# A change to a kernel

A Trainium2 kernel in raw Bass. Each change is traced through the code before it is run; then its result is given, and at the end why.

## The inputs

From the reference program:

~~~python
D_MODEL = 1024
BATCH = 1
SEQ = 1024
DEPTH = 1
DEC_BATCH = 8
DEC_SEQ = 1
PAST_LEN = 8192
PAGE_SIZE = 128
HEAD_DIM = 64
DSA_GROUPS = ((128, 1), (512, 4), (2048, 16))
DSA_HG = 4
DSA_NG = len(DSA_GROUPS)
DSA_HEADS = DSA_HG * DSA_NG
DSA_OUT = DSA_HG * HEAD_DIM
MLA_HEADS = 8
MLA_NOPE = 64
MLA_ROPE = 32
MLA_V = 64
MLA_Q_LORA = 384
MLA_KV_LORA = 256
MLA_ROW = MLA_KV_LORA + MLA_ROPE
MLA_OUT = MLA_HEADS * MLA_V
MLA_SCALE = (MLA_NOPE + MLA_ROPE) ** -0.5
ROPE_THETA = 10000.0
MEM_TOKENS = 256
MEM_HEADS = 4
MEM_HEAD_DIM = 64
MEM_WIDTH = MEM_HEADS * MEM_HEAD_DIM
D_FF = 4 * D_MODEL
REL_BUCKETS = 32
REL_MAX_DIST = 2048
EPS = 1e-6
Q_BLOCK = 128
IN_SIZES = (DSA_HEADS * HEAD_DIM,) * 3 + (MLA_Q_LORA, MLA_KV_LORA, MLA_ROPE, D_MODEL, D_MODEL)
IN_WIDTH = sum(IN_SIZES)
kernel_name = 'hybrid_dilated_mla_memory_decoder_step'
~~~

The reference program's inputs, by name, type and shape:

~~~text
x_prompt: float32 [1, 1024, 1024]
x_sample: float32 [8, 1, 1024]
mem_prompt: float32 [1, 256, 1024]
cache_dsa_w128: float32 [1, 8, 128, 2, 4, 64]
cache_dsa_w512: float32 [1, 8, 512, 2, 4, 64]
cache_dsa_w2048: float32 [1, 8, 2048, 2, 4, 64]
cache_mla: float32 [1, 640, 128, 288]
cache_mem_kv: float32 [1, 8, 256, 2, 4, 64]
page_table: int32 [8, 64]
rel_bias: float32 [32, 12]
g_mix: float32 [1, 1024]
w_in: float32 [1, 1024, 5024]
g_q: float32 [1, 384]
w_uq: float32 [1, 384, 768]
g_kv: float32 [1, 256]
w_uk: float32 [1, 256, 8, 64]
w_uv: float32 [1, 256, 8, 64]
w_pa: float32 [1, 256, 1024]
w_pb: float32 [1, 512, 1024]
w_o: float32 [1, 1024, 1024]
g_cross: float32 [1, 1024]
g_mem: float32 [1, 1024]
w_cq: float32 [1, 1024, 256]
w_ckv: float32 [1, 1024, 512]
w_co: float32 [1, 256, 1024]
g_mlp: float32 [1, 1024]
w_up: float32 [1, 1024, 4096]
w_down: float32 [1, 4096, 1024]
g_final: float32 [1024]
~~~

## The kernel

This version passes the check below. Parts that the changes do not touch are left out, as marked.

~~~python
from contextlib import ExitStack
import numpy as np
import concourse.bass as bass
from concourse import mybir
F32 = mybir.dt.float32
F32R = mybir.dt.float32r
I32 = mybir.dt.int32
ALU = mybir.AluOpType
ACT = mybir.ActivationFunctionType
AX_X = mybir.AxisListType.X
P = 128
D = 1024
# ... lines 13 to 24 left out
HD = 64
TAPS = 128
GW = HG * HD
DSA_W = NG * GW
# ... lines 29 to 32 left out
H = 8
NOPE, ROPE, VD = 64, 32, 64
# ... lines 35 to 60 left out
        self.eng, self.sem, self.n = eng, sem, 0
# ... lines 62 to 74 left out
def class_tiles():
    units = []
    for g, (w, d) in enumerate(GROUPS):
# ... lines 78 to 87 left out
def stage_dsa(nc, ins, outs, dsa, top, sem, sb, ps, mats, ones, qkvT, oaT, obT, rel_scr, rec_scr, s_out,
              n_out, ident_n):
    units = class_tiles()
    NUN = len(units)
# ... lines 92 to 97 left out
    kvt = sb(smp, "s_kv_tile", [P, NG * NB, GW])
    kv_in = [sem(f"s_kv_in{f}") for f in range(2)]
    HB = NB // 2
    def load_taps(sp, f, which):
        for g, (w, d) in enumerate(GROUPS):
# ... lines 103 to 106 left out
    with nc.Block() as block:
# ... lines 108 to 119 left out
        def _(sp):
# ... lines 121 to 123 left out
            for g, (w, _d) in enumerate(GROUPS):
                for which in range(2):
                    sp.dma_start(outs[f"s_dsa_w{w}"][0, :, w - 1, which].rearrange("b h d -> b (h d)"),
                                 skv[:, 1 + which, g * GW:(g + 1) * GW]).then_inc(s_kept, 16)
    with ExitStack() as st:
        NK = 4
        ROWS = NB * HG
        prod = sb(st, "s_prod", [P, NG, GW])
# ... lines 132 to 146 left out
        with nc.Block() as block:
# ... lines 148 to 158 left out
            def _(pe):
# ... lines 160 to 184 left out
                last.then_inc(diag_spread, 1)
                pe.wait_ge(pd_ready, 1)
                pe.wait_ge(p_copied, 1)
                for c in range(2):
                    for g in range(NG):
                        nc.tensor.matmul(ps[:, 7, c * ROWS:(c + 1) * ROWS],
                                         skv[:, 2, g * GW + c * P:g * GW + (c + 1) * P], pd[:, g, :],
                                         start=(g == 0 and c == 0), stop=False, skip_group_check=True)
                for f in range(2):
                    pe.wait_ge(kv_in[f], 16 * 2 * NG)
                for c in range(2):
                    for b in range(NB):
                        for g in range(NG):
                            last = nc.tensor.matmul(ps[:, 7, c * ROWS + b * HG:c * ROWS + (b + 1) * HG],
                                                    kvt[:, g * NB + b, c * P:(c + 1) * P],
                                                    ptk[:, g, b * HG:(b + 1) * HG], start=False,
                                                    stop=(c == 1 and b == NB - 1 and g == NG - 1),
                                                    skip_group_check=True)
                last.then_inc(s_summed, 1)
            @block.scalar
            def _(act):
                act.wait_ge(maxed, 1)
                nc.scalar.activation(sfull[:].rearrange("p g n -> p (g n)"), sfull[:].rearrange("p g n -> p (g n)"),
                                     ACT.Exp, bias=stat[:, 1:2], accum_out=stat[:, 2:3]).then_inc(s_exp, 1)
            @block.vector
            def _(dve):
                link = Link(dve, own)
                link(nc.vector.tensor_tensor(qk[:], qkvT[:, Q0:Q0 + 2 * NG, SEQ:T], qkvT[:, K0:K0 + 2 * NG, SEQ:T],
                                             ALU.mult))
                for j in range(2 * NG):
                    last = nc.vector.tensor_tensor(
                        qkm[:, j], sub(qk[:, j, 0:1], [1, NB], [0, HG]),
                        sub(hm[:, (j % 2) * HG:(j % 2) * HG + 1], [0, NB], [1, HG]), ALU.mult)
                last.then_inc(masked, 1)
                for b in range(NB):
                    dve.wait_ge(q_spread, b + 1)
                    dve.wait_ge(kv_in[b // HB], 16 * NG)
                    nc.vector.tensor_tensor(prod[:], sub(kvt[:, b, 0:1], [NB * GW, NG], [1, GW]),
                                            sub(ps[:, 2 * (b % 2), 0:1], [GW, NG], [1, GW]), ALU.mult).then_inc(q_used, 1)
                    dve.wait_ge(q_used, b + 1)
                    nc.vector.tensor_reduce(sc[:, :, b, :], prod[:].rearrange("p g (h d) -> p g h d", h=HG),
                                            AX_X, ALU.add).then_inc(k_used, 1)
                    dve.wait_ge(k_used, b + 1)
                nc.vector.tensor_copy(stat[:, 3:4], ones[0:ROWS, 0:1]).then_inc(tapped, 1)
                dve.wait_ge(s_turned, 1)
                dve.wait_ge(bias_in, 16 * NB)
                nc.vector.scalar_tensor_tensor(out=sfull[:, :, 0:TAPS], in0=ps[0:ROWS, 4, 0:3 * P].rearrange("p (g n) -> p g n", g=NG),
                                               scalar=HD ** -0.5, in1=sbias[:, :, 0:TAPS], op0=ALU.mult, op1=ALU.add)
                link(nc.vector.scalar_tensor_tensor(out=sfull[:, :, TAPS:TAPS + 1],
                                                    in0=ps[0:ROWS, 4, 384:384 + NG].rearrange("p (g n) -> p g n", n=1),
                                                    scalar=HD ** -0.5, in1=sbias[:, :, TAPS:TAPS + 1], op0=ALU.mult, op1=ALU.add))
                link(nc.vector.tensor_reduce(stat[:, 0:1], sfull[:].rearrange("p g n -> p (g n)"), AX_X, ALU.max))
                nc.vector.tensor_scalar(stat[:, 1:2], stat[:, 0:1], -1.0, None, ALU.mult).then_inc(maxed, 1)
                dve.wait_ge(s_exp, 1)
                link(nc.vector.reciprocal(stat[:, 3:4], stat[:, 2:3]))
                nc.vector.tensor_scalar(sfull[:], sfull[:], stat[:, 3:4], None, ALU.mult).then_inc(normed, 1)
                dve.wait_ge(normed, 1)
                for g in range(NG):
                    last = nc.vector.tensor_scalar(pnew[:, g, :], mats[0:ROWS, C_E:C_E + NB], sfull[:, g, TAPS:TAPS + 1], None,
                                                   ALU.mult)
                last.then_inc(diag_made, 1)
                dve.wait_ge(p_turned, 1)
                nc.vector.tensor_copy(ptk[:].rearrange("p g n -> p (g n)"), ps[:, 5, 0:NG * ROWS]).then_inc(p_copied, 1)
                dve.wait_ge(diag_spread, 1)
                nc.vector.tensor_copy(pd[:].rearrange("p g n -> p (g n)"), ps[0:NB, 6, 0:NG * ROWS]).then_inc(pd_ready, 1)
                dve.wait_ge(s_summed, 1)
                for h in range(HG):
                    part = slice(HD * (h % 2), HD * (h % 2) + HD)
                    nc.vector.tensor_copy(oaT[part, h // 2, SEQ:T],
                                          sub(ps[part, 7, (h // 2) * ROWS + h:(h // 2) * ROWS + h + 1], [HG, NB]))
    smp.close()
    vtok = sb(dsa, "vtok", [P, NUN, GW])
    tabs = ExitStack()
    tab01 = sb(tabs, "tab01", [P, 2, HG, 2 * P])
    tab2 = sb(tabs, "tab2", [P, HG, P])
    sc = sb(tabs, "dsa_sc", [P, 2, HG, 2 * P])
    pt = obT[:].rearrange("p c t -> p (c t)")[:, 0:2 * HG * 2 * P].rearrange("p (s h k n) -> p s h k n", s=2, h=HG, k=2)
    tab_in, flipped = sem("tab_in"), sem("tab_flipped")
    def rel_rows(g, start, n):
        a = rel_scr[g * HG:g * HG + 1, start:start + 1]
# ... lines 265 to 271 stand in the diff
        kunits = [u for u, (g, i, *_r) in enumerate(units) if stored(g, i)]
        def rows_of(g, i, which):
            w, d = GROUPS[g]
            buf = outs[f"p_dsa_w{w}"][0, 0][:, which].rearrange("r h d -> r (h d)")
            if g == 0:
                return buf
            if g == 1:
                return buf.rearrange("(n r) f -> r n f", r=d)[i // 2]
            return buf.rearrange("(n r) f -> r n f", r=d // 2)[i]
        with nc.Block() as block:
            @block.tensor
            def _(pe):
                for u, (g, i, q, _prev, _d) in enumerate(units):
                    if u >= 2:
                        pe.wait_ge(copied, u - 1)
                    for c in range(2):
# ... lines 288 to 295 stand in the diff
                pe.wait_ge(tab_in, 16 * 3)
# ... lines 297 to 305 stand in the diff
                                         ps[:, 2 + 2 * g:4 + 2 * g, :].rearrange("p a n -> p (a n)"), ACT.Copy)
                act.wait_ge(flipped, 5)
# ... lines 308 to 320 stand in the diff
                    sp.dma_start(sc[:, g], rel_rows(g, 0, 2 * P)).then_inc(tab_in, 16)
                sp.dma_start(pt[:, 0, :, 0, :], rel_rows(3, P, P)).then_inc(tab_in, 16)
                for n, u in enumerate(kunits):
                    g, i = units[u][:2]
# ... lines 325 to 330 stand in the diff
    with ExitStack() as st:
        rec = sb(st, "dsa_rec", [P, 4, GW + 2 * HG])
        negm = sb(st, "dsa_negm", [P, 2, HG])
        scored, biased, own = sem("dsa_scored"), sem("dsa_biased"), sem("dsa_own")
        maxed, probs, turned = sem("dsa_maxed"), sem("dsa_probs"), sem("dsa_turned")
        pt_a, pt_v, summed, recd = sem("dsa_pt_a"), sem("dsa_pt_v"), sem("dsa_summed"), sem("dsa_recd")
        rec_out = [sem(f"rec_out{s}") for s in range(4)]
        with nc.Block() as block:
            @block.sync
            def _(sp):
                for u, (g, i, q, _prev, d) in enumerate(units):
                    sp.wait_ge(recd, u + 1)
                    if g == 0:
                        dst = rec_scr[i * P:(i + 1) * P, g, :]
                    elif g == 1:
                        dst = rec_scr[:, g, :].rearrange("(n r) f -> r n f", r=d)[i // 2, (i % 2) * P:(i % 2 + 1) * P]
                    else:
                        dst = rec_scr[:, g, :].rearrange("(n r) f -> r n f", r=d // 2)[i]
                    sp.dma_start(dst, rec[:, u % 4, :]).then_inc(rec_out[u % 4], 16)
                for s in range(4):
                    sp.wait_ge(rec_out[s], 16 * NUN // 4)
            @block.tensor
            def _(pe):
                def score(u):
                    g, i, (base, dims), prev, d = units[u]
                    if u >= 2:
                        pe.wait_ge(biased, u - 1)
                    kb, kd = (base - P * d, [[d, 2 * P]]) if prev else (base, dims)
                    n = 2 * P if prev else P
                    for h in range(HG):
                        part = slice(HD * (h % 2), HD * (h % 2) + HD)
                        last = nc.tensor.matmul(
                            ps[:, 2 * (u % 2) + h % 2, (h // 2) * 256:(h // 2) * 256 + n],
                            pick(Q0 + 2 * g + h // 2, part, base, dims),
                            pick(K0 + 2 * g + h // 2, part, kb, kd), start=True, stop=True)
                    last.then_inc(scored, 1)
                def turn(u):
                    prev = units[u][3]
                    pe.wait_ge(probs, u + 1)
                    if u >= 1:
                        pe.wait_ge(pt_a, u)
                        pe.wait_ge(pt_v, u)
                    for h in range(HG):
                        for kt in range(2 if prev else 1):
                            last = nc.tensor.transpose(ps[:, 4 + h // 2, (h % 2) * 256 + kt * P:(h % 2) * 256 + (kt + 1) * P],
                                                       sc[:, u % 2, h, kt * P:(kt + 1) * P], ident)
                    last.then_inc(turned, 1)
                def apply(u):
                    prev = units[u][3]
                    pe.wait_ge(pt_a, u + 1)
                    pe.wait_ge(pt_v, u + 1)
                    if u >= 2:
                        pe.wait_ge(recd, u - 1)
                    for h in range(HG):
                        nk = 2 if prev else 1
                        for kt in range(nk):
                            v = vtok[:, u - (nk - 1) + kt, h * HD:(h + 1) * HD]
                            last = nc.tensor.matmul(ps[:, 6 + u % 2, h * HD:(h + 1) * HD], pt[:, u % 2, h, kt, :], v,
                                                    start=(kt == 0), stop=(kt == nk - 1))
                    last.then_inc(summed, 1)
                score(0)
                for u in range(NUN + 1):
                    if u + 1 < NUN:
                        score(u + 1)
                    if u < NUN:
                        turn(u)
                    if u >= 1:
                        apply(u - 1)
            @block.scalar
            def _(act):
                def exps(u):
                    n = 2 * P if units[u][3] else P
                    act.wait_ge(maxed, u + 1)
                    for h in range(HG):
                        last = nc.scalar.activation(sc[:, u % 2, h, 0:n], sc[:, u % 2, h, 0:n], ACT.Exp,
                                                    bias=negm[:, u % 2, h:h + 1],
                                                    accum_out=rec[:, u % 4, GW + HG + h:GW + HG + h + 1])
                    last.then_inc(probs, 1)
                exps(0)
                for u in range(NUN):
                    if u + 1 < NUN:
                        exps(u + 1)
                    act.wait_ge(turned, u + 1)
# ... lines 414 to 416 left out
                    nc.scalar.activation(pt[:, u % 2, 2:4, 0:k, :],
                                         ps[:, 5, :].rearrange("p (h k n) -> p h k n", h=2, k=2)[:, :, 0:k, :],
                                         ACT.Copy).then_inc(pt_a, 1)
            @block.vector
            def _(dve):
                link = Link(dve, own)
                def front(u):
# ... lines 424 to 427 left out
                    if u >= 2:
                        dve.wait_ge(turned, u - 1)
# ... lines 430 to 438 left out
                    link(nc.vector.tensor_reduce(rec[:, u % 4, GW:GW + HG], sc[:, u % 2, :, 0:n], AX_X, ALU.max))
                    nc.vector.tensor_scalar(negm[:, u % 2, :], rec[:, u % 4, GW:GW + HG], -1.0, None,
                                            ALU.mult).then_inc(maxed, 1)
                front(0)
                for u in range(NUN + 1):
                    if u + 1 < NUN:
                        front(u + 1)
                    if u < NUN:
                        k = 2 if units[u][3] else 1
                        dve.wait_ge(turned, u + 1)
# ... lines 449 to 453 left out
                    if u >= 1:
                        dve.wait_ge(summed, u)
                        nc.vector.tensor_copy(rec[:, (u - 1) % 4, 0:GW], ps[:, 6 + (u - 1) % 2, 0:GW]).then_inc(recd, 1)
    tabs.close()
    with ExitStack() as st:
        RW = GW + 2 * HG
# ... lines 460 to 467 left out
        merged, turned = sem("mrg_merged"), sem("mrg_turned")
        with nc.Block() as block:
# ... lines 470 to 479 left out
            def _(dve):
# ... lines 481 to 483 left out
                def weights(f):
                    dve.wait_ge(rec_in[f], 16 * HT)
                    r = rt[:, f * HT:(f + 1) * HT]
                    link(nc.vector.tensor_reduce(mx[:, f], by_head(r[:, :, :, GW:GW + HG]), AX_X, ALU.max))
                    nc.vector.tensor_tensor(wt[:, f], r[:, :, :, GW:GW + HG],
                                            sub(mx[:, f, 0, 0:1], [HG, HT], [0, NG], [1, HG]), ALU.subtract).then_inc(shifted, 1)
                    dve.wait_ge(weighed, f + 1)
                    link(nc.vector.tensor_tensor(wl[:, f], wt[:, f], r[:, :, :, GW + HG:RW], ALU.mult))
# ... lines 492 to 495 left out
                def out_copy(t):
                    dve.wait_ge(turned, t + 1)
                    nc.vector.tensor_copy(oaT[:, :, t * P:(t + 1) * P],
                                          ps[:, t % 2, 0:GW].rearrange("p (c n) -> p c n", c=2))
                for t in range(QT):
# ... lines 501 to 505 left out
                    link(nc.vector.tensor_tensor(r[:, 0, 0:GW], r[:, 0, 0:GW], r[:, 1, 0:GW], ALU.add))
                    nc.vector.tensor_tensor(r[:, 0, 0:GW], r[:, 0, 0:GW], r[:, 2, 0:GW], ALU.add).then_inc(merged, 1)
# ... lines 508 to 511 left out
            def _(pe):
                for t in range(QT):
# ... lines 514 to 516 left out
                    last.then_inc(turned, 1)
def stage_mla(nc, ins, outs, top, sem, sb, ps, mats, ones, gq, gkv, latT, lat, obT, part_scr, s_copy, end_phase,
# ... lines 519 to 532 left out
    vtok = sb(mla, "mla_vtok", [P, QT, H * VD])
    wuk = sb(mla, "wuk", [P, 2, H // 2, 2 * NOPE])
    with ExitStack() as st:
# ... lines 536 to 557 left out
        projected, copied = sem("uq_projected"), sem("uq_copied")
# ... lines 559 to 563 left out
        with nc.Block() as block, nc.allow_non_contiguous_dma(reason="weights as they lie"):
# ... lines 565 to 578 left out
            def _(pe):
# ... lines 580 to 585 left out
                for c in range(H // 2 + 2):
                    if c >= 2:
                        pe.wait_ge(copied, c - 1)
# ... lines 589 to 593 left out
                pe.wait_ge(copied, H // 2 + 2)
# ... lines 595 to 627 left out
            def _(act):
                for c in range(H // 2 + 2):
                    act.wait_ge(projected, c + 1)
                    dst = qnT[:, c] if c < H // 2 else qraw[:, c - H // 2]
                    nc.scalar.activation(dst.rearrange("p (a t) -> p a t", a=NT), ps[:, 3 * (c % 2):3 * (c % 2) + 3, 0:TC],
                                         ACT.Copy).then_inc(copied, 1)
                for t in range(QT):
                    act.wait_ge(v_made, t + 1)
                    nc.scalar.activation(vtok[:, t, :], ps[:, 4 + t % 2, :], ACT.Copy).then_inc(v_copied, 1)
# ... lines 637 to 640 left out
            def _(dve):
# ... lines 642 to 645 left out
                dve.wait_ge(copied, H // 2 + 2)
# ... lines 647 to 671 left out
    with ExitStack() as st:
# ... lines 673 to 679 left out
        k_made, k_copied = sem("k_made"), sem("k_copied")
# ... lines 681 to 683 left out
        turned = [sem("mla_turned_lo"), sem("mla_turned_hi")]
# ... lines 685 to 689 left out
        def his(u):
            return sum(1 for _h, t in tiles[:u] if t >= 4)
        with nc.Block() as block:
            @block.sync
            def _(sp):
                sp.dma_start(table[:], ins["page_table"].rearrange("b n -> (b n)")[None, :]).then_inc(tab_in, 16)
                sp.wait_ge(tab_in, 16)
                for g, (w, _d) in enumerate(GROUPS):
# ... lines 698 to 702 left out
            def _(pe):
                def keys(h, half):
                    if 2 * h + half > 0:
                        pe.wait_ge(k_copied, 2 * h + half)
# ... lines 707 to 711 left out
                def score(u):
                    h, t = tiles[u]
                    if t == 0:
# ... lines 715 to 718 left out
                        pe.wait_ge(k_copied, 2 * h + 2)
# ... lines 720 to 728 left out
                def turn(u):
                    t = tiles[u][1]
                    pe.wait_ge(probs, u + 1)
                    for hi in range(t // 4 + 1):
                        done = his(u) if hi else u
                        if done:
                            pe.wait_ge(pt_copied[hi], done)
# ... lines 736 to 738 left out
                        last.then_inc(turned[hi], 1)
                def apply(u):
# ... lines 741 to 746 left out
                    for k in range(t + 1):
                        last = nc.tensor.matmul(ps[:, 6, 0:VD], pt[:, u % 2, k, :], vtok[:, k, h * VD:(h + 1) * VD],
# ... lines 749 to 753 left out
                for u, (h, t) in enumerate(tiles):
# ... lines 755 to 770 left out
            def _(act):
                def key_copy(h, half):
                    act.wait_ge(k_made, 2 * h + half + 1)
                    nc.scalar.activation(kh[0:NOPE, h % 2, half * 512:(half + 1) * 512], ps[0:NOPE, 7, :],
                                         ACT.Copy).then_inc(k_copied, 1)
                def exp(u):
                    n = (tiles[u][1] + 1) * P
                    act.wait_ge(maxed, u + 1)
                    if u >= 2:
                        act.wait_ge(turned[0], u - 1)
                        if his(u - 1):
                            act.wait_ge(turned[1], his(u - 1))
# ... lines 783 to 787 left out
                nc.scalar.activation(qh[0:NOPE, 0, :], qnT[0:NOPE, 0, 0:SEQ], ACT.Copy).then_inc(q0_set, 1)
                nc.scalar.activation(qh[NOPE:HR, 0, :], qrT[0:ROPE, 0, 0:SEQ], ACT.Copy).then_inc(q0_set, 1)
# ... lines 790 to 792 left out
                for u, (h, t) in enumerate(tiles):
                    if u + 1 < N_U:
                        exp(u + 1)
                    if t >= 4:
                        act.wait_ge(turned[1], his(u + 1))
                        if u >= 2:
                            act.wait_ge(applied, u - 1)
                        nc.scalar.activation(pt[:, u % 2, 4:t + 1, :].rearrange("p k n -> p (k n)"),
                                             ps[:, 5, 0:(t - 3) * P], ACT.Copy).then_inc(pt_copied[1], 1)
                    if t in (1, 3) and h + 1 < H:
                        key_copy(h + 1, t // 2)
                for t in range(1, QT, 2):
                    act.wait_ge(o_turned, t + 1)
                    nc.scalar.activation(obT[:, :, t * P:(t + 1) * P], ps[:, t % 4, :].rearrange("p (c n) -> p c n", c=4),
                                         ACT.Copy).then_inc(ob_copied[1], 1)
            @block.vector
            def _(dve):
# ... lines 810 to 831 left out
                for u, (h, t) in enumerate(tiles):
# ... lines 833 to 836 left out
                    dve.wait_ge(turned[0], u + 1)
# ... lines 838 to 870 left out
    with ExitStack() as st:
# ... lines 872 to 909 left out
        with nc.Block() as block:
# ... lines 911 to 1002 left out
            def _(act):
                def front(b, v, u):
# ... lines 1005 to 1010 left out
                    nc.scalar.activation(rc[:, s], rows[:, v, :, KL:ROW], ACT.Copy).then_inc(r_packed, 1)
                    if v == 0:
# ... lines 1013 to 1015 left out
                        nc.scalar.activation(q_now[:], src[0], ACT.Copy).then_inc(q_set, 1)
                        nc.scalar.activation(qr_now[:], src[1], ACT.Copy).then_inc(q_set, 1)
                    for g in (1, 3):
                        act.wait_ge(t_made[1], u * 2 + (g // 2 + 1))
                        nc.scalar.activation(rt[:, :, g * 512:(g + 1) * 512], ps[:, 2:4, :], ACT.Copy
# ... lines 1021 to 1064 left out
    with ExitStack() as st:
# ... lines 1066 to 1079 left out
        shifted, weighed, done, turned = sem("mm_shifted"), sem("mm_weighed"), sem("mm_done"), sem("mm_turned")
        copied, unlat = sem("mm_copied"), sem("mm_unlat")
        with nc.Block() as block:
# ... lines 1083 to 1093 left out
            def _(pe):
# ... lines 1095 to 1098 left out
                pe.wait_ge(done, 1)
                for c in range(2):
                    last = nc.tensor.transpose(ps[:, 1, c * BH:(c + 1) * BH], accm[:, c * P:(c + 1) * P], ident_n(BH))
                last.then_inc(turned, 1)
                pe.wait_ge(copied, 1)
# ... lines 1104 to 1113 left out
            def _(dve):
# ... lines 1115 to 1137 left out
                nc.vector.tensor_scalar(accm[:], accm[:], stat[:, 3:4], None, ALU.mult).then_inc(done, 1)
                dve.wait_ge(turned, 1)
                nc.vector.tensor_copy(olS[:].rearrange("p c n -> p (c n)"), ps[:, 1, 0:2 * BH]).then_inc(copied, 1)
# ... lines 1141 to 1146 left out
def stage_rest(nc, ins, outs, top, sem, sb, ps, mats, ones, eps, gains, oaT, obT, x_scr, xnl_scr, rstd_scr, s_out, n_out, ident_n,
# ... lines 1148 to 1202 left out
    with ExitStack() as mg:
# ... lines 1204 to 1208 left out
        with ExitStack() as st:
# ... lines 1210 to 1224 left out
            with nc.Block() as block:
                @block.sync
                def _(sp):
                    def step(i):
                        for j, (off, w, kc) in enumerate(((OFF_GA, w_pa, 2), (OFF_GB, w_pb, 4))):
# ... lines 1230 to 1278 left out
                def _(act):
                    def upper(i, j):
# ... lines 1281 to 1285 left out
                        nc.scalar.activation(wh[:, j], raw[:, j], ACT.Copy).then_inc(hi_made[j], 1)
# ... lines 1287 to 1328 left out
        with ExitStack() as st:
# ... lines 1330 to 1337 left out
            with nc.Block() as block:
# ... lines 1339 to 1357 left out
                def _(act):
# ... lines 1359 to 1363 left out
                    for k in range(2):
                        nc.scalar.activation(xnh[:, k], mT[:, k], ACT.Copy).then_inc(m_hi, 1)
                    for c in range(KD):
# ... lines 1367 to 1370 left out
                        nc.scalar.activation(wh[:, s], raw[:, s], ACT.Copy).then_inc(hi_made[s], 1)
                        if c == 0:
                            for k in range(2, KD):
                                nc.scalar.activation(xnh[:, k], mT[:, k], ACT.Copy).then_inc(m_hi, 1)
# ... lines 1375 to 1412 left out
    with ExitStack() as ca:
        xnT = sb(ca, "cross_xn", [P, KD, T])
        rstd = oaT[:, 1]
        W2 = 2 * GW
# ... lines 1417 to 1420 left out
        with ExitStack() as st:
# ... lines 1422 to 1425 left out
            wcq = sb(st, "w_cq_sb", [P, KD, GW])
            stat = sb(st, "mem_stat", [P, 3, MT])
            mem_in, w_in, wcq_in, own = sem("mem_in"), sem("cross_w_in"), sem("wcq_in"), sem("mem_own")
            squared, scaled, turned, copied = sem("mem_squared"), sem("mem_scaled"), sem("mem_turned"), sem("mem_copied")
            q_made, q_copied, kv_made, kv_copied = sem("cq_made"), sem("cq_copied"), sem("ckv_made"), sem("ckv_copied")
# ... lines 1431 to 1433 left out
            with nc.Block() as block:
                @block.sync
                def _(sp):
# ... lines 1437 to 1439 left out
                    sp.wait_ge(kv_copied, MT)
# ... lines 1441 to 1443 left out
                def _(act):
# ... lines 1445 to 1448 left out
                    for k in range(KD):
                        nc.scalar.activation(xnT[:, k], hT[:, k], ACT.Copy, scale=gains[:, 1, k:k + 1]).then_inc(x_scaled, 1)
# ... lines 1451 to 1457 left out
                def _(dve):
# ... lines 1459 to 1470 left out
                    for n in range(KD // 2):
                        dve.wait_ge(turned, n + 1)
# ... lines 1473 to 1475 left out
                        last.then_inc(copied, 1)
                    for t in range(MT):
                        dve.wait_ge(kv_made, t + 1)
                        nc.vector.tensor_copy(mkv[:, t], ps[:, 6 + t, :]).then_inc(kv_copied, 1)
# ... lines 1480 to 1482 left out
                def _(pe):
# ... lines 1484 to 1499 left out
                    for n in range(KD // 2):
                        if n >= 2:
                            pe.wait_ge(copied, n - 1)
# ... lines 1503 to 1506 left out
                        last.then_inc(turned, 1)
                    pe.wait_ge(copied, KD // 2)
# ... lines 1509 to 1514 left out
                    pe.wait_ge(kv_copied, MT)
# ... lines 1516 to 1522 left out
        with ExitStack() as st:
# ... lines 1524 to 1527 left out
            normed, turned, pt_a, pt_v = sem("ca_normed"), sem("ca_turned"), sem("ca_pt_a"), sem("ca_pt_v")
            summed, o_copied = sem("ca_summed"), sem("ca_o_copied")
            with nc.Block() as block:
# ... lines 1531 to 1535 left out
                def _(pe):
# ... lines 1537 to 1545 left out
                    def turn(u):
# ... lines 1547 to 1554 left out
                        last.then_inc(turned, 1)
                    def apply(u):
# ... lines 1557 to 1560 left out
                        for h in range(HG):
                            for k in range(MT):
                                last = nc.tensor.matmul(ps[0:HD, 6 + u % 2, h * P:(h + 1) * P],
                                                        mkv[:, k, GW + h * HD:GW + (h + 1) * HD], pt[:, u % 2, h, k, :],
# ... lines 1565 to 1575 left out
                def _(act):
                    def exps(u):
                        act.wait_ge(maxed, u + 1)
                        if u >= 2:
                            act.wait_ge(turned, u - 1)
# ... lines 1581 to 1587 left out
                    for u in range(QT):
                        if u + 1 < QT:
                            exps(u + 1)
                        act.wait_ge(turned, u + 1)
                        if u >= 2:
                            act.wait_ge(summed, u - 1)
                        nc.scalar.activation(pt[:, u % 2, 2:4].rearrange("p h k n -> p (h k n)"), ps[:, 5, :], ACT.Copy).then_inc(pt_a, 1)
                @block.vector
                def _(dve):
# ... lines 1597 to 1610 left out
                    for u in range(QT + 1):
                        if u + 1 < QT:
                            front(u + 1)
                        if u < QT:
                            dve.wait_ge(turned, u + 1)
# ... lines 1616 to 1627 left out
        with ExitStack() as st:
            ROWS = NB * HG
            qtok = sb(st, "cs_qtok", [NB, GW])
            prod = sb(st, "cs_prod", [P, 2, GW])
# ... lines 1632 to 1636 left out
            own, scored, turned, maxed = sem("cs_own"), sem("cs_scored"), sem("cs_turned"), sem("cs_maxed")
            probs, normed, p_turned, p_copied, summed = (sem("cs_probs"), sem("cs_normed"), sem("cs_p_turned"),
                                                         sem("cs_p_copied"), sem("cs_summed"))
            with nc.Block() as block:
                @block.tensor
                def _(pe):
# ... lines 1643 to 1646 left out
                    for b in range(NB):
                        if b >= 2:
                            pe.wait_ge(q_used, b - 1)
                        nc.tensor.matmul(ps[:, b % 2, 0:GW], sub(mats[0:NB, C_ID + b:C_ID + b + 1], [0, P]), qtok[:],
# ... lines 1651 to 1654 left out
                    last.then_inc(turned, 1)
# ... lines 1656 to 1660 left out
                    for c in range(2):
                        for b in range(NB):
                            for t in range(MT):
                                last = nc.tensor.matmul(ps[:, 5, c * ROWS + b * HG:c * ROWS + (b + 1) * HG],
                                                        kvt[:, b, t, GW + c * P:GW + (c + 1) * P],
# ... lines 1666 to 1673 left out
                def _(dve):
                    link = Link(dve, own)
                    dve.wait_ge(q_turned, 1)
                    nc.vector.tensor_copy(qtok[:], ps[0:NB, 4, 0:GW]).then_inc(q_tok, 1)
                    for b in range(NB):
                        dve.wait_ge(q_spread, b + 1)
                        dve.wait_ge(kv_in[b], 16)
                        for t in range(MT):
                            last = nc.vector.tensor_tensor(prod[:, t, :], kvt[:, b, t, 0:GW], ps[:, b % 2, 0:GW], ALU.mult)
# ... lines 1683 to 1686 left out
                    dve.wait_ge(turned, 1)
# ... lines 1688 to 1702 left out
    with ExitStack() as st:
# ... lines 1704 to 1720 left out
        with nc.Block() as block:
# ... lines 1722 to 1757 left out
            def _(act):
                def upper_x(lo, hi):
                    for k in range(lo, hi):
                        nc.scalar.activation(xnh[:, k], hT[:, k], ACT.Copy, scale=gains[:, 2, k:k + 1]).then_inc(x_upper, 1)
# ... lines 1762 to 1768 left out
                def step(i, last=False):
                    for j in range(2 * KD):
# ... lines 1771 to 1773 left out
                        nc.scalar.activation(wh[:, s], raw[:, s], ACT.Copy).then_inc(hi_made[s], 1)
# ... lines 1775 to 1778 left out
                        if 1 <= j <= KD:
                            at_least(act, squared, i * KD + j)
                            nc.scalar.activation(uh[:, j - 1], sq[:, 1 - s], ACT.Copy).then_inc(u_hi, 1)
# ... lines 1782 to 1857 left out
    with ExitStack() as st:
# ... lines 1859 to 1862 left out
        turned, copied = sem("y_turned"), sem("y_copied")
        y_out = [sem("y_out0"), sem("y_out1")]
        with nc.Block() as block:
            @block.tensor
            def _(pe):
# ... lines 1868 to 1872 left out
                for t in range(QT + 1):
                    n = P if t < QT else NB
                    if t >= 2:
                        pe.wait_ge(copied, t - 1)
# ... lines 1877 to 1879 left out
                    last.then_inc(turned, 1)
# ... lines 1881 to 1887 left out
            def _(dve):
# ... lines 1889 to 1893 left out
                for t in range(QT + 1):
                    n = P if t < QT else NB
                    dve.wait_ge(turned, t + 1)
                    if t >= 2:
                        dve.wait_ge(y_out[t % 2], 16 * (t // 2))
                    nc.vector.scalar_tensor_tensor(
                        out=y[0:n, t % 2, :].rearrange("p (a n) -> p a n", a=2),
                        in0=ps[0:n, 2 * (t % 2):2 * (t % 2) + 2, :], scalar=stat[0:n, 1, t:t + 1],
                        in1=gb[0:n].rearrange("p (a n) -> p a n", a=2), op0=ALU.mult, op1=ALU.mult).then_inc(copied, 1)
            @block.sync
            def _(sp):
                g = ins["g_final"][0:1]
                sp.dma_start(gb[:], bass.AP(tensor=g.tensor, offset=g.offset, ap=[[0, P], [1, D]])).then_inc(g_in, 16)
                for t in range(QT + 1):
                    n = P if t < QT else NB
                    sp.wait_ge(copied, t + 1)
# ... lines 1910 to 1913 left out
def build(nc, ins, outs):
    top = ExitStack()
    with top:
        phase_sems = []
        def sem(name):
            phase_sems.append(nc.alloc_semaphore(name=name))
            return phase_sems[-1]
# ... lines 1921 to 1928 left out
        ps = top.enter_context(nc.psum_tensor("ps", [P, 8, 512], F32))
# ... lines 1930 to 1941 left out
        rec_scr = dram("rec_scr", [SEQ, NG, GW + 2 * HG])
# ... lines 1943 to 2012 left out
        with ExitStack() as st:
# ... lines 2014 to 2024 left out
            with nc.Block() as block, nc.allow_non_contiguous_dma(reason="gains are short columns"):
# ... lines 2026 to 2036 left out
                def _(act):
# ... lines 2038 to 2040 left out
                    for n, name in enumerate(("g_mix", "g_cross", "g_mlp", "g_final", "g_mem")):
# ... lines 2042 to 2046 left out
                    for t in range(QT + 1):
# ... lines 2048 to 2051 left out
                        if t == 4:
                            act.wait_ge(rel_copied, NTAB)
                            for r, (g, _step) in enumerate(TABLES):
# ... lines 2055 to 2108 left out
        with inp:
# ... lines 2110 to 2124 left out
            with nc.Block() as block, nc.allow_non_contiguous_dma(reason="narrow rope columns"):
# ... lines 2126 to 2165 left out
                def _(act):
                    def upper(s, i, extra=0):
                        act.wait_ge(landed[s], i * 16 + 16 + extra)
                        at_least(act, used[s], i)
                        nc.scalar.activation(wh[:, s], raw[:, s], ACT.Copy).then_inc(hi_made[s], 1)
                    def upper_x(lo, hi):
                        for k in range(lo, hi):
                            nc.scalar.activation(xnh[:, k], hT[:, k], ACT.Copy, scale=gains[:, 0, k:k + 1]).then_inc(x_hi, 1)
# ... lines 2174 to 2243 left out
def constants():
# ... lines 2245 to 2258 left out
    for g, (group, d) in enumerate(TABLES):
# ... lines 2260 to 2293 left out
~~~

## The check

Each version is built for the chip and then run in the instruction-level simulator with its race detector on. The run must end, and the outputs must be finite and agree with the reference within bounds. A version can fail by a data race, a semaphore race, a deadlock, NaN or inf, wrong values, a read of memory that it has not written, or a refusal by the build. The simulator fills memory that was never written with NaN and refuses most reads of bytes that still belong to an earlier tile. The race detector takes semaphore waits and drains, with what follows from them, as order. Queue order serves between TensorE's matmuls and transposes, except in the row-tile case below; on another engine it does not order a compute instruction's write after an earlier compute instruction's read, whatever the distance. It also counts as data races, when nothing orders them, two engines on one PSUM bank and 32-partition quadrant, reads included; two matmuls from different row tiles of one tiling mode into one bank and quadrant; and two Pool instructions in which different Q7 cores both read or both write the same 16 partitions, the cores being counted from each operand's start partition. A wait on an engine's compute instruction covers its earlier compute instructions. Most reads of SBUF or PSUM bytes last written under another tensor's name are refused, padding included.

## Change 1, to the kernel above

~~~diff
--- before.py
+++ after.py
@@ -265,7 +265,7 @@
         return bass.AP(tensor=a.tensor, offset=a.offset, ap=[[1, P], [VROW, HG], [1, n]])
     with ExitStack() as st:
         kst = sb(st, "kst", [P, 2, GW])
-        turned, copied = sem("kv_turned"), sem("kv_copied")
+        turned, copied, k_copied = sem("kv_turned"), sem("kv_copied"), sem("k_copied_out")
         k_stored = [sem("k_stored0"), sem("k_stored1")]
         def stored(g, i):
             return (g == 0 and i == QT - 1) or (g == 1 and i % 2 == 1) or g == 2
@@ -288,8 +288,11 @@
                         last = nc.tensor.transpose(ps[:, u % 2, 256 + c * P:256 + (c + 1) * P],
                                                    pick(V0 + 2 * g + c, slice(0, P), *q), ident)
                     if u in kunits:
+                        n = kunits.index(u)
+                        if n >= 2:
+                            pe.wait_ge(k_copied, n - 1)
                         for c in range(2):
-                            last = nc.tensor.transpose(ps[:, u % 2, c * P:(c + 1) * P],
+                            last = nc.tensor.transpose(ps[:, 6 + n % 2, c * P:(c + 1) * P],
                                                        pick(K0 + 2 * g + c, slice(0, P), *q), ident)
                     last.then_inc(turned, 1)
                 flip = mats[:, C_FLIP:C_FLIP + P]
@@ -297,9 +300,13 @@
                 for n in range(4):
                     nc.tensor.matmul(ps[:, 2 + n, :], flip, sc[:, n // 2, 2 * (n % 2):2 * (n % 2) + 2, :].rearrange("p h n -> p (h n)"),
                                      start=True, stop=True).then_inc(flipped, 1)
+                pe.wait_ge(k_copied, len(kunits))
                 nc.tensor.matmul(ps[:, 6, :], flip, pt[:, 0, :, 0, :], start=True, stop=True).then_inc(flipped, 1)
             @block.scalar
             def _(act):
+                for u in range(NUN):
+                    act.wait_ge(turned, u + 1)
+                    nc.scalar.activation(vtok[:, u, :], ps[:, u % 2, 256:512], ACT.Copy).then_inc(copied, 1)
                 for g in range(2):
                     act.wait_ge(flipped, 2 * g + 2)
                     nc.scalar.activation(tab01[:, g].rearrange("p h n -> p (h n)"),
@@ -308,13 +315,11 @@
                 nc.scalar.activation(tab2[:].rearrange("p h n -> p (h n)"), ps[:, 6, :], ACT.Copy)
             @block.vector
             def _(dve):
-                for u in range(NUN):
+                for n, u in enumerate(kunits):
                     dve.wait_ge(turned, u + 1)
-                    if u in kunits:
-                        n = kunits.index(u)
+                    if n >= 2:
                         dve.wait_ge(k_stored[n % 2], n // 2 * 16)
-                        nc.vector.tensor_copy(kst[:, n % 2, :], ps[:, u % 2, 0:GW])
-                    nc.vector.tensor_copy(vtok[:, u, :], ps[:, u % 2, 256:512]).then_inc(copied, 1)
+                    nc.vector.tensor_copy(kst[:, n % 2, :], ps[:, 6 + n % 2, 0:GW]).then_inc(k_copied, 1)
             @block.sync
             def _(sp):
                 for g in range(2):
@@ -325,6 +330,7 @@
                     sp.wait_ge(copied, u + 1)
                     sp.dma_start(rows_of(g, i, 1), vtok[:, u, :]).then_inc(s_out, 16)
                     n_out[0] += 1
+                    sp.wait_ge(k_copied, n + 1)
                     sp.dma_start(rows_of(g, i, 0), kst[:, n % 2, :]).then_inc(k_stored[n % 2], 16)
                 for s in range(2):
                     sp.wait_ge(k_stored[s], 16 * ((len(kunits) + 1 - s) // 2))
~~~

### Trace

1. The diff, hunk by hunk.
 - Semaphores: a third one, `k_copied`, named "k_copied_out".
 - PE loop: the K transposes leave `ps[:, u % 2, 0:256]` for `ps[:, 6 + n % 2, 0:256]`, with a wait on `k_copied` from n = 2.
 - PE tail: `pe.wait_ge(k_copied, len(kunits))` before the flip into bank 6. ACT gains the V loop, which writes `vtok` and increments `copied`.
 - DVE keeps only the K copies into `kst`, now over `kunits`, with `k_copied` incremented.
 - SP: `sp.wait_ge(k_copied, n + 1)` before the `kst` store.

2. Sizes. `stored` with QT = 8 takes g = 0 at i = 7, g = 1 at odd i, and all of g = 2. The body of `class_tiles` is left out. The indexing `i // 2` with d = 4 and `rearrange(... r=d // 2)[i]` with d = 16 point to 8 units per group over 1024 tokens, so NUN = 24. Then `kunits` = 7, 9, 11, 13, 15, 16..23, which is 13 entries, n = 0..12. The reasoning below needs only the ascending order, not the exact number.

3. V path, first trips. PE u = 0 writes bank 0 columns 256:512, and `last` increments `turned` to 1. PE u = 1 writes bank 1. For u = 2 PE waits `copied` >= 1. ACT u = 0 waits `turned` >= 1, reads bank 0 and sets `copied` to 1. Could PE write bank 0 while ACT reads it? The wait `pe.wait_ge(copied, u - 1)` covers exactly the copy of u - 2, the last user of that bank. At u = 23 PE waits 22, so the copy of u = 21 from bank 1 is complete. The bank is now shared by PE and ACT alone.

4. Does `turned` cover both transposes of a unit? At u = 7 `last` is the second K transpose. The Trainium skill's tensor-engine page states that matmuls start and complete in program order, so an increment on the last one covers the V transposes before it. ACT and DVE both wait `turned` >= 8 for it. Both waits are on a count that only PE raises, one at a time.

5. K path by hand. n = 0 (u = 7) writes bank 6; n = 1 (u = 9) writes bank 7; n = 2 (u = 11) waits `k_copied` >= 1, which DVE raises after reading bank 6 for n = 0. A middle trip: n = 7 (u = 18) uses bank 7 and waits 6, so copies 0..5 are done, n = 5 of bank 7 included. The last: n = 12 (u = 23) uses bank 6 and waits 11, covering n = 10. DVE reading bank 6 + n % 2 can overlap PE writing the other of the two banks, or bank 0 or 1, which the PSUM page of the Trainium skill allows, since only the same bank and quadrant collide.

6. ACT and DVE now run side by side for the same unit. Can they meet in one bank? ACT reads bank 0 or 1 in the loop, while DVE reads bank 6 or 7. The old code had both column halves in one bank; with V on ACT and K still there, two readers would have collided. The K move to banks 6 and 7 removes that meeting. ACT later reads banks 2..5, then bank 6 after `flipped` >= 5.

7. Bank 6 at the tail. The fifth flip matmul writes all 512 columns of bank 6. DVE may still be reading n = 12 from it. The preceding `pe.wait_ge(k_copied, len(kunits))` waits 13, reached only after that copy completes. ACT's read of bank 6 then needs `flipped` = 5, after every DVE read of the block. The four flips before it use banks 2..5, which no V or K instruction touches.

8. `kst` slots. DVE n = 0 and 1 write fresh slots without a wait; the removed wait there was for 0, so nothing is lost. n = 2 waits `k_stored[0]` >= 16, the store of n = 0. n = 3 waits `k_stored[1]` >= 16. n = 12 waits `k_stored[0]` >= 96, six stores: 0, 2, 4, 6, 8, 10. Could a later store in flight fill the count early? Store n + 2 is issued after `k_copied` >= n + 3, and that copy itself waited for the full count of store n. So one DMA per semaphore is in flight, as the DMA page's rule asks.

9. The SP read of `kst`: `copied` once implied the DVE K copy, but ACT raises it now. SP therefore needs another edge, and `sp.wait_ge(k_copied, n + 1)` stands before the `kst` DMA. The `vtok` store follows `sp.wait_ge(copied, u + 1)`, which now means ACT's completed write of that unit. Both edges name the writer's own completion.

10. Is there a cycle? PE at n = 12 needs DVE n = 10; DVE n = 10 needs `turned` of u = 21 and store n = 8; SP's store 8 needs `copied` for u = 19 and `k_copied` 9. All refer to earlier units. ACT's V loop waits only on `turned`, and its table copies come after it, on `flipped`. PE raises `flipped` 1..4 after the `tab_in` wait, whose three DMAs SP issues before its own stores. For the final wait of 13, DVE n = 12 needs `turned` 24 and store n = 10, both reachable. The final SP waits are 7 and 6 stores, matching seven even and six odd n. No wait points forward.

11. Semaphore rules. `copied` is incremented by ACT only, `k_copied` by DVE only, `turned` by PE only. The name "k_copied_out" differs from "k_copied" of the MLA stage. It is allocated through `sem`, so it joins `phase_sems` like its neighbours. One more semaphore is a small growth; the phase total cannot be formed from the printed lines.

12. Legality and values. ACT reads fp32 PSUM `[P, 256]` and writes SBUF `vtok` of the same shape; the Trainium skill gives ScalarE both accesses. `Copy` leaves the value as it is. The K transposes fill 256 of 512 columns, within one bank, and DVE reads exactly 0:GW = 0:256, written just before under the name `ps`. Transposes of one unit write disjoint columns and do not accumulate; the flip matmul has `start=True`, and so do the first matmuls per head of the next block's `apply`. Leftover bits in banks 6 and 7 therefore add nothing.

13. `vtok` is now written by ACT and read by PE in the next `nc.Block`. The block boundary separates them, as it does for `tab01`, written by ACT in this block and used in the next block. `n` in the PE body is local and is rebound by the flip loop; `n` and `u` in DVE come from `enumerate(kunits)`. No index slips.

14. Weighing. No fault was met. The riskiest new access is the flip into bank 6 against DVE's last K read, closed by `pe.wait_ge(k_copied, len(kunits))`; next is SP's read of `kst`, closed by `sp.wait_ge(k_copied, n + 1)`. The forecast is that the version passes.

Verdict before the run: it passes the check (chance of passing: 94 in 100).

### Result

The version passed the check.

## Why change 1 passed

A near version failed with a data race:

~~~text
PsumBankConflict: PSUM bank conflict (core 0): Activation READ(ps) and the earlier DVE READ(ps) both use PSUM bank 1, partitions 0-31, and nothing orders them: the earlier instruction is DVE instruction #117 and engine Activation is only synchronized with DVE instructions through #116.
Prior Instruction I-1700 : DVE TensorCopy wait:S[kv_turned]>=8 out=[dt.float32@kst_set:[[512, 128], [1, 256]]] in=[dt.float32@ps_set+512:[[4096, 128], [1, 256]]]  update:S[k_copied_out]++1
[cut]
~~~

From that version to this one (the hunks that bear on the fault; one other is left out):

~~~diff
--- before.py
+++ after.py
@@ -267,5 +267,4 @@
         kst = sb(st, "kst", [P, 2, GW])
         turned, copied, k_copied = sem("kv_turned"), sem("kv_copied"), sem("k_copied_out")
-        bank = (0, 1, 7)
         k_stored = [sem("k_stored0"), sem("k_stored1")]
         def stored(g, i):
@@ -284,15 +283,15 @@
             def _(pe):
                 for u, (g, i, q, _prev, _d) in enumerate(units):
-                    if u >= 3:
-                        pe.wait_ge(copied, u - 2)
-                        done = sum(1 for k in kunits if k <= u - 3)
-                        if done:
-                            pe.wait_ge(k_copied, done)
+                    if u >= 2:
+                        pe.wait_ge(copied, u - 1)
                     for c in range(2):
-                        last = nc.tensor.transpose(ps[:, bank[u % 3], 256 + c * P:256 + (c + 1) * P],
+                        last = nc.tensor.transpose(ps[:, u % 2, 256 + c * P:256 + (c + 1) * P],
                                                    pick(V0 + 2 * g + c, slice(0, P), *q), ident)
                     if u in kunits:
+                        n = kunits.index(u)
+                        if n >= 2:
+                            pe.wait_ge(k_copied, n - 1)
                         for c in range(2):
-                            last = nc.tensor.transpose(ps[:, bank[u % 3], c * P:(c + 1) * P],
+                            last = nc.tensor.transpose(ps[:, 6 + n % 2, c * P:(c + 1) * P],
                                                        pick(K0 + 2 * g + c, slice(0, P), *q), ident)
                     last.then_inc(turned, 1)
@@ -307,5 +307,5 @@
                 for u in range(NUN):
                     act.wait_ge(turned, u + 1)
-                    nc.scalar.activation(vtok[:, u, :], ps[:, bank[u % 3], 256:512], ACT.Copy).then_inc(copied, 1)
+                    nc.scalar.activation(vtok[:, u, :], ps[:, u % 2, 256:512], ACT.Copy).then_inc(copied, 1)
                 for g in range(2):
                     act.wait_ge(flipped, 2 * g + 2)
@@ -320,5 +320,5 @@
                     if n >= 2:
                         dve.wait_ge(k_stored[n % 2], n // 2 * 16)
-                    nc.vector.tensor_copy(kst[:, n % 2, :], ps[:, bank[u % 3], 0:GW]).then_inc(k_copied, 1)
+                    nc.vector.tensor_copy(kst[:, n % 2, :], ps[:, 6 + n % 2, 0:GW]).then_inc(k_copied, 1)
             @block.sync
             def _(sp):
~~~

The easiest place to break was the split of one unit's two copies over two engines. ACT copies V and DVE copies K, and both are released by the same `turned` count. Nothing orders one copy against the other.

What keeps this right is a difference of bank. K is transposed into `ps[:, 6 + n % 2, ...]` and DVE reads `ps[:, 6 + n % 2, 0:GW]`, while ACT reads `ps[:, u % 2, 256:512]`.

The near version put both halves into `bank[u % 3]`. For u = 7, the first K unit, `bank[7 % 3]` is bank 1. Its message names DVE I-1700, which waits `S[kv_turned]>=8` and reads from offset 512, that is bank 1, and an Activation read of the same bank. That read is likely the `vtok` copy of u = 7; the printed message is cut off before its id.

Disjoint columns did not help. The deciding rule is that two engines may not use one bank and 32-partition quadrant unordered, reads included. The message states it, and the PSUM page of the Trainium skill reports read against read colliding on trn2. The waits on `k_copied` printed for the near version hold back PE, not ACT, so they did not order the two copies of one unit.

The trace in hindsight. The forecast was right. Step 6 decided it: it asked whether ACT and DVE can meet in one bank and answered that "The K move to banks 6 and 7 removes that meeting". The near version's run confirms the collision that step described.



The counts hold on recount: 13 K units, the waits 6 for n = 7 and 11 for n = 12, the `k_stored[0]` wait of 96, and final waits for 7 and 6 stores. Steps 2 to 5, 7, 8 and 10 use unit numbers or counts that rest on the left-out body of `class_tiles`.

The pass settles, for the checker, the left-open semaphore space of step 11 and the block boundary of step 13. Step 14 ranked the flip into bank 6 as riskiest, whereas the run that failed broke at step 6's place.

To carry over. When two copies out of one PSUM bank are split between ScalarE and VectorE under the same producer wait, check that they read different banks or different 32-partition quadrants, or are ordered, because disjoint columns do not prevent a collision, reads included.
